# A change to a kernel

A Trainium2 kernel in Tile. Each change is traced through the code before it is run; then its result is given, and at the end why.

## The inputs

From the reference program:

~~~python
D_MODEL = 1024
BATCH = 1
SEQ = 512
DEPTH = 2
A_HEADS = 8
A_HEAD_DIM = 64
IDX_HEADS = 8
IDX_DIM = 64
TOPK_MAX = 256
B_HEADS = 8
Q_RANK = 256
KV_RANK = 128
NOPE_DIM = 64
ROPE_DIM = 32
V_DIM = 64
ROPE_THETA = 10000.0
NUM_BUCKETS = 32
MAX_DISTANCE = 128
D_FF = 2816
CONV_WIDTH = 3
Q_BLOCK = 128
LN_EPS = 1e-5
RMS_EPS = 1e-6
DEEPNORM_ALPHA = (2 * DEPTH) ** 0.25
DEEPNORM_BETA = (8 * DEPTH) ** -0.25
A_WIDTH = A_HEADS * A_HEAD_DIM
B_WIDTH = B_HEADS * V_DIM
SPLIT_SIZES = (A_WIDTH, A_WIDTH, A_WIDTH, IDX_HEADS * IDX_DIM, IDX_DIM, IDX_HEADS,
               Q_RANK, KV_RANK, ROPE_DIM, D_MODEL, D_MODEL)
IN_WIDTH = sum(SPLIT_SIZES)
CHUNK = 64
N_A_LAYERS = DEPTH // 2
N_B_LAYERS = DEPTH - N_A_LAYERS
RET_HEADS = 8
RET_QK_DIM = D_MODEL // RET_HEADS
RET_V_DIM = 2 * RET_QK_DIM
RET_QK_WIDTH = RET_HEADS * RET_QK_DIM
RET_WIDTH = RET_HEADS * RET_V_DIM
RET_IN_WIDTH = 2 * RET_QK_WIDTH + 2 * RET_WIDTH
DIFF_HEADS = 8
DIFF_V_DIM = 2 * DIFF_HEAD_DIM
EPS = 1e-6
def setup_inputs(seed=0):
    out = dict(first_inputs(seed))
    for name, value in second_inputs(seed + 1).items():
        if name != "x":
            out[name + "_2"] = value
    return out
def setup_inputs(seed=0):
    import zlib
    import numpy as np
    out = dict(_drawn_inputs(seed))
    spreads = {}
    factors = {'rel_bias': 8.0,
     'b_ada': 4.835,
     'q_norm_g': 8.0,
     'kv_norm_g': 8.0,
     'conv_b': 8.0,
     'kv_norm_2': 3.154,
     'lam_q2_2': 25.488,
     'lam_k2_2': 200.0,
     'sub_norm_b_2': 119.314,
     'lam_k1_2': 4.104}
    for name, (base, spread) in spreads.items():
        noise = np.random.default_rng([zlib.crc32(name.encode()), seed]).standard_normal(out[name].shape)
        drawn = base * np.exp(spread * noise) if base else spread * noise
        out[name] = jnp.asarray(drawn.astype(out[name].dtype))
    for name, factor in factors.items():
        out[name] = (out[name] * factor).astype(out[name].dtype)
    return out
~~~

## The kernel

This version passes the check below. Parts that the changes do not touch are left out, as marked.

~~~python
import math
from contextlib import ExitStack
import numpy as np
import concourse.bass as bass
import concourse.tile as tile
from concourse import mybir
from concourse._compat import with_exitstack
F32 = mybir.dt.float32
F32R = mybir.dt.float32r
I32 = mybir.dt.int32
BF16 = mybir.dt.bfloat16
AF = mybir.ActivationFunctionType
ALU = mybir.AluOpType
P = 128
S = 512
D = 1024
KD = D // P
NT = S // P
DEPTH = 2
HEADS = 8
D_FF = 2816
NF = D_FF // P
BUCKETS = 32
TOPK = 128
ALPHA = (2 * DEPTH) ** 0.25
LN_EPS = 1e-5
RMS_EPS = 1e-6
RAW, RING = 2, 3
NEG = -1e30
TAKEN = -1e38
LAMBDA_INIT = 0.8 - 0.6 * math.exp(-0.3 * (DEPTH - 1))
_VECS = [("c", KD)]
# ... lines 33 to 40 left out
NV = _o
def _t5_thresholds():
    n = np.arange(0, 512)
    ratio = np.log(np.maximum(n, 1) / 16.0) / math.log(8.0)
    bucket = np.where(n < 16, n, np.minimum(16 + np.floor(ratio * 16 + 1e-9).astype(np.int64), BUCKETS - 1))
    return [int(np.argmax(bucket >= b)) for b in range(BUCKETS)]
# ... lines 47 to 81 left out
def kernel_body(ctx: ExitStack, tc: tile.TileContext, A: dict, out: bass.AP, upto=99, probe=None):
    nc = tc.nc
    const = ctx.enter_context(tc.tile_pool(name="const", bufs=1))
    wp = ctx.enter_context(tc.tile_pool(name="wp", bufs=RING))
    big = ctx.enter_context(tc.tile_pool(name="big", bufs=8))
    mid = ctx.enter_context(tc.tile_pool(name="mid", bufs=1))
    tiny = ctx.enter_context(tc.tile_pool(name="tiny", bufs=24))
    psum = ctx.enter_context(tc.tile_pool(name="psum", bufs=2, space=bass.MemoryType.PSUM))
    dram = ctx.enter_context(tc.tile_pool(name="dram", bufs=1, space=bass.MemoryType.DRAM))
    count = [0]
    def nm(s):
        count[0] += 1
        return f"{s}_{count[0]}"
    slots = {"t": 20, "l": 5, "pT": 10, "d": 8, "ada": 4, "acc": 2}
    def m_t(shape=(P, S), dt=F32, tag="t"):
        return mid.tile(list(shape), dt, tag=tag, name=nm(tag), bufs=slots[tag])
    def d_t(shape=(P, S), dt=F32):
        return m_t(shape, dt, "d")
    def from_dram(src, n=S, tag="d"):
        t = m_t(tag=tag)
        nc.sync.dma_start(t[:, :n], src)
        return t[:, :n] if n < S else t
    def spill(t):
        d = dram.tile([P, S], F32, name=nm("keep"))
        nc.gpsimd.dma_start(d, t)
        return d
    def b_t(shape=(P, 4, S), dt=F32R):
        return big.tile(list(shape), dt, tag="b", name=nm("b"))
    banks = {"pj": 3, "lg": 2, "tr": 2, "po": 1}
    def ps_t(shape=(P, S), tag="pj"):
        return psum.tile(list(shape), F32, tag=tag, name=nm(tag), bufs=banks[tag])
    def all_banks():
        t = [ps_t(tag=tag) for tag in ("tr", "tr", "pj", "pj", "pj", "lg", "lg", "po")]
        return [t[2 * i:2 * i + 2] for i in range(NT)]
    class Feed:
        def __init__(self):
            self.q = []
        def add(self, *gens):
            self.q += gens
        def tick(self, n=1):
            while n and self.q:
                try:
                    next(self.q[0])
                    n -= 1
                except StopIteration:
                    self.q.pop(0)
        def until(self, done):
            while not done():
                assert self.q
                self.tick()
        def flush(self):
            while self.q:
                self.tick()
    bg = Feed()
    def s_t(shape):
        return tiny.tile(list(shape), F32, tag="s", name=nm("s"))
    act = nc.scalar.activation
    vts = nc.vector.tensor_scalar
    vtt = nc.vector.tensor_tensor
    stt = nc.vector.scalar_tensor_tensor
    def f(ap):
        return ap.bitcast(F32)
    def split_sb(src, hi, lo):
        act(hi, src, AF.Copy)
        vtt(lo, src, f(hi), op=ALU.subtract)
    def split_new(src, tag="t"):
        n = src.shape[-1]
        hi, lo = m_t(dt=F32R, tag=tag)[:, :n], m_t(dt=F32R, tag=tag)[:, :n]
        split_sb(src, hi, lo)
        return hi, lo
    def mm3(ps, parts, start=True, stop=True):
        n = 3 * len(parts)
        i = 0
        for a, b in ((0, 2), (0, 3), (1, 2)):
            for p in parts:
                nc.tensor.matmul(ps, lhsT=p[a], rhs=p[b], start=start and i == 0, stop=stop and i == n - 1)
                i += 1
    def wload(src, n=1024):
        raw = wp.tile([P, 1024], F32, tag="raw", name=nm("raw"), bufs=RAW)
        nc.sync.dma_start(raw[:, :n], src)
        hi = wp.tile([P, 1024], F32R, tag="hi", name=nm("hi"))
        lo = wp.tile([P, 1024], F32R, tag="lo", name=nm("lo"))
        split_sb(raw[:, :n], hi[:, :n], lo[:, :n])
        return hi, lo
    def proj_T(hT, w, n=P):
        ps = ps_t()
        mm3(ps[:n], [(w[0][:, k * n:(k + 1) * n], w[1][:, k * n:(k + 1) * n], hT[0][k // 4][:, k % 4, :],
                      hT[1][k // 4][:, k % 4, :]) for k in range(KD)])
        return ps
    def proj_g(hT, src, done):
        w, ps = wload(src), ps_t()
        for n, (a, b) in enumerate(((0, 0), (0, 1), (1, 0))):
            for k in range(KD):
                nc.tensor.matmul(ps, lhsT=w[a][:, k * P:(k + 1) * P], rhs=hT[b][k // 4][:, k % 4, :],
                                 start=n == 0 and k == 0, stop=n == 2 and k == KD - 1)
            yield
        done(ps)
    def cload(name, src, shape, dt=F32):
        t = const.tile(list(shape), dt, tag=name, name=name)
        nc.scalar.dma_start(t, src)
        return t
    ident = cload("ident", A["ident"], [P, P])
    vec = cload("vec", A["vec"], [P, NV])
    small = cload("small", A["small"], [P, 4])
    tri = cload("tri", A["tri"], [P, S])
    def V(name):
        o, w = VOFF[name]
        return vec[:, o:o + w]
    ones_f = const.tile([P, 2], F32, tag="ones_f", name="ones_f")
    nc.vector.memset(ones_f, 1.0)
    ones = const.tile([P, 2], F32R, tag="ones", name="ones")
    nc.vector.tensor_copy(ones, ones_f)
    mhalf = const.tile([P, 4], F32, tag="mhalf", name="mhalf")
    nc.vector.memset(mhalf, -0.5)
    def rows(src, n):
        return bass.AP(tensor=src.tensor, offset=src.offset, ap=[[0, P], [1, n]])
    def rsqrt(var, eps, n, mul=1.0):
        v = s_t([P, 4])
        vts(v[:, :n], var, mul, eps, op0=ALU.mult, op1=ALU.add)
        r = s_t([P, 4])
        nc.gpsimd.tensor_tensor(r[:, :n], v[:, :n], mhalf[:, :n], op=ALU.pow)
        return r
    silu_c = const.tile([P, KD], F32, tag="silu_c", name="silu_c")
    act(silu_c, V("c"), AF.Silu)
    mod = {}
    def mod_acc(l, i, early, out):
        acc = [m_t(tag="acc"), m_t(tag="acc")]
        for k in range(KD):
            src = A["w_ada"][l, k * P:(k + 1) * P, i * D:(i + 1) * D]
            if early:
                raw = wp.tile([P, 1024], F32, tag="raw", name=nm("raw"), bufs=RAW)
                nc.sync.dma_start(raw, src)
                part = [raw[:, q * S:(q + 1) * S] for q in range(2)]
            else:
                part = [m_t(tag="ada") for q in range(2)]
                for q in range(2):
                    nc.sync.dma_start(part[q], src[:, q * S:(q + 1) * S])
            for q in range(2):
                if k == 0:
                    vts(acc[q], part[q], silu_c[:, 0:1], None, op0=ALU.mult)
                else:
                    stt(acc[q], part[q], silu_c[:, k:k + 1], acc[q], op0=ALU.mult, op1=ALU.add)
            yield
        out += [split_new(t) for t in acc]
        yield
        yield
    def mod_cols(l, i, early=False):
        acc = []
        yield from mod_acc(l, i, early, acc)
        ps = ps_t([P, KD, 2])
        for k in range(KD):
            c = slice((k % 4) * P, (k % 4 + 1) * P)
            for a in range(2):
                nc.tensor.matmul(ps[:, k, :], lhsT=acc[k // 4][a][:, c], rhs=ones, start=a == 0, stop=a == 1)
        r = const.tile([P, KD], F32, tag=f"mod{i}", name=nm("mod"))
        vtt(r, ps[:, :, 0], V(f"b_ada{l}")[:, i * KD:(i + 1) * KD], op=ALU.add)
        mod[l, i] = r
    def mod_row(l, i, scale):
        acc = []
        yield from mod_acc(l, i, False, acc)
        d = dram.tile([1, D], F32, name=nm("row"))
        for q in range(2):
            brow = m_t(tag="ada")
            o = i * D + q * S
            nc.sync.dma_start(brow[0:1, :], A["b_ada"][l:l + 1, o:o + S])
            ps = ps_t()
            for a in range(2):
                nc.tensor.matmul(ps[0:2], lhsT=ones, rhs=acc[q][a], start=a == 0, stop=a == 1)
            g = m_t()
            vtt(g[0:1], ps[0:1], brow[0:1], op=ALU.add)
            vts(g[0:1], g[0:1], scale, None, op0=ALU.mult)
            nc.gpsimd.dma_start(d[0:1, q * S:(q + 1) * S], g[0:1])
        mod[l, i] = d[0]
    def to_T(z, tt, outs):
        for q in range(2):
            ps = ps_t([P, 4, P], "tr")
            for k in range(4):
                nc.tensor.transpose(ps[:, k, :], z[q][:, k * P:(k + 1) * P], ident)
            cols = slice(tt * P, (tt + 1) * P)
            for a, b, hT in outs:
                hf = m_t([P, 4, P], tag="l")
                for k in range(4):
                    c = q * 4 + k
                    if k % 2:
                        act(hf[:, k, :], ps[:, k, :], AF.Identity, scale=a[:, c:c + 1],
                            bias=0.0 if b is None else b[:, c:c + 1])
                    elif b is None:
                        vts(hf[:, k, :], ps[:, k, :], a[:, c:c + 1], None, op0=ALU.mult)
                    else:
                        vts(hf[:, k, :], ps[:, k, :], a[:, c:c + 1], b[:, c:c + 1], op0=ALU.mult, op1=ALU.add)
                split_sb(hf, hT[0][q][:, :, cols], hT[1][q][:, :, cols])
    def new_hT():
        return [b_t(), b_t()], [b_t(), b_t()]
    def position_tables():
        pI = m_t(dt=I32)
        nc.sync.dma_start(pI, rows(A["positions"], S))
        pf = m_t()
        nc.vector.tensor_copy(pf, pI)
        rI = m_t(dt=I32)
        vtt(rI, pI, pI[:, 0:1].to_broadcast([P, S]), op=ALU.subtract)
        rel = m_t()
        nc.vector.tensor_copy(rel, rI)
        ang = m_t()
        vts(ang, pf, small[:, 1:2], None, op0=ALU.mult)
        tabs = []
        big_ = 12582912.0
        c1, c2 = 6.28125, float(np.float32(0.00193500518798828125))
        c3 = float(np.float32(2 * math.pi - c1 - c2))
        for turn, add in ((0.25, math.pi / 2), (0.0, 0.0)):
            k = m_t()
            vts(k, ang, 1.0 / (2 * math.pi), turn, op0=ALU.mult, op1=ALU.add)
            vts(k, k, big_, None, op0=ALU.add)
            vts(k, k, -big_, None, op0=ALU.add)
            r = m_t()
            stt(r, k, -c1, ang, op0=ALU.mult, op1=ALU.add)
            stt(r, k, -c2, r, op0=ALU.mult, op1=ALU.add)
            stt(r, k, -c3, r, op0=ALU.mult, op1=ALU.add)
            vts(r, r, add, 3.1415925, op0=ALU.add, op1=ALU.min)
            vts(r, r, -3.1415925, None, op0=ALU.max)
            t = const.tile([P, S], F32, tag=f"rope{len(tabs)}", name=f"rope{len(tabs)}")
            act(t, r, AF.Sin)
            tabs.append(t)
        vts(tabs[1], tabs[1], small[:, 2:3], None, op0=ALU.mult)
        return rel, tabs[0], tabs[1]
    bias_d = dram.tile([HEADS, S, S], F32, name="bias_d")
    def rel_bias(rel):
        rb = V("relb")
        dl = s_t([P, 8])
        vtt(dl, rb[:, 0:8], rb[:, 8:16], op=ALU.subtract)
        vts(dl, dl, 8.0, None, op0=ALU.mult)
        dh, dr = [s_t([P, 8]).bitcast(F32R) for _ in range(2)]
        nc.vector.tensor_copy(dh, dl)
        vtt(dr, dl, f(dh), op=ALU.subtract)
        tabs = [m_t([P, 4, P], F32R) for _ in range(2)]
        zero = m_t([P, 4, P], tag="ada")
        nc.vector.memset(zero, 0.0)
        for t, d in zip(tabs, (dh, dr)):
            nc.vector.tensor_copy(t, zero)
            for g in range(4):
                for q in range(4):
                    c = g * 32 + q * 8
                    nc.vector.tensor_copy(t[q * 32:(q + 1) * 32, g, c:c + 8], f(d)[q * 32:(q + 1) * 32, :])
        thr = const.tile([P, P], F32, tag="thr", name="thr")
        for q in range(4):
            r = slice(q * 32, (q + 1) * 32)
            vts(thr[r], rel[r, q::4], small[r, 0:1], None, op0=ALU.subtract)
        for s in range(S // 16):
            n = (s // 8 + 1) * P
            ps = ps_t(tag="lg")
            for g in range(4):
                m = m_t(dt=F32R, tag="pT")
                vts(m[:, :n], rel[:, :n], thr[:, s * 4 + g:s * 4 + g + 1], None, op0=ALU.is_le)
                for i in range(2):
                    nc.tensor.matmul(ps[:, :n], lhsT=tabs[i][:, g, :], rhs=m[:, :n], start=g == 0 and i == 0,
                                     stop=g == 3 and i == 1)
            o = m_t(tag="ada")
            act(o[:, :n], ps[:, :n], AF.Copy)
            dst = bass.AP(tensor=bias_d.tensor, offset=bias_d.offset + s * 16 * S,
                          ap=[[S, 16], [S * S, HEADS], [1, n]])
            nc.gpsimd.dma_start(dst, o[:, :n])
            yield
    def softmax_rows(ps, mask, n, scale, l=None):
        l = m_t(tag="l") if l is None else l
        mx = s_t([P, 1])
        nc.vector.tensor_tensor_reduce(l[:, :n], ps[:, :n], mask, scale=-scale, scalar=3e38, op0=ALU.add,
                                       op1=ALU.min, accum_out=mx)
        sm = s_t([P, 1])
        act(l[:, :n], l[:, :n], AF.Exp, bias=mx, scale=-1.0, accum_out=sm)
        return l, sm
    def recip(x):
        r = s_t([P, 1])
        nc.vector.reciprocal(r, x)
        return r
    def new_pT(g):
        return [[m_t([P, 2, 256], F32R, "pT") for _ in range(2)] for _ in range(g + 1)]
    def p_to_T(p, i, pT):
        ps = ps_t([P, 4, P], "tr")
        for j in range(i + 1):
            nc.tensor.transpose(ps[:, j, :], p[:, j * P:(j + 1) * P], ident)
        c = slice((i % 2) * P, (i % 2 + 1) * P)
        for g in range(i // 2 + 1):
            m = min(2, i + 1 - 2 * g)
            hi, lo = [t[:, :m, c] for t in pT[g]]
            src = ps[:, 2 * g:2 * g + m, :]
            act(hi, src, AF.Copy)
            vtt(lo, src, f(hi), op=ALU.subtract)
    def attend(prep, vst, mask, scale, y, tick):
        units = [(h, i) for h in range(HEADS) for i in range(NT)]
        qk, soft, pT, po, masks = {0: prep(0)}, {}, {}, {}, {}
        for n in range(-2, len(units) + 6):
            if 0 <= n + 2 < len(units):
                masks[n + 2] = mask(*units[n + 2])
            if 0 <= n < len(units):
# ... lines 375 to 383 left out
                p, sm = softmax_rows(ps, m[0], w, scale, m[1])
                act(p[:, :w], p[:, :w], AF.Copy, scale=recip(sm))
                soft[n] = p
            if 0 <= n - 3 < len(units):
# ... lines 388 to 391 left out
            if 0 <= n - 5 < len(units) and units[n - 5][1] % 2:
                h, i = units[n - 5]
                g = i // 2
                if g == 0:
                    po[h] = ps_t(tag="po")
                w = pT.pop((h, g))
                for st in range(2 * g + 2):
                    o = P if st == 2 * g + 1 else 0
                    for a in range(2):
                        nc.tensor.matmul(po[h][:, g * 256 + o:(g + 1) * 256], lhsT=vst[h // 4][:, st, h % 4, :, :],
                                         rhs=w[st // 2][a][:, st % 2, o:], start=st == 0 and a == 0,
                                         stop=st == 2 * g + 1 and a == 1)
                if g == 1:
                    if h % 2 == 0:
                        y[h // 2] = m_t()
                    t = m_t(tag="l")
                    act(t[0:64], po[h][64:128], AF.Copy)
                    vtt(y[h // 2][(h % 2) * 64:(h % 2) * 64 + 64], po[h][0:64], t[0:64], op=ALU.add)
            if n >= 0:
                tick()
    def v_stack(vst, ps, tt):
        for g in range(2):
            src = ps[:, g * 256:(g + 1) * 256].rearrange("p (h d) -> p h d", h=4)
            act(vst[g][:, tt, :, 0, :], src, AF.Copy)
            vtt(vst[g][:, tt, :, 1, :], src, f(vst[g][:, tt, :, 0, :]), op=ALU.subtract)
    def new_vst():
        return [b_t([P, 4, 4, 2, 64]) for _ in range(2)]
    def mixer(l, hT, tabs):
        cosr, sinr = tabs
        if probe:
            probe("@misc", None)
        bg.tick(2)
        w = wload(A["w_in"][l, 0])
        ps = proj_T(hT, w)
        ik = m_t(dt=F32R), m_t(dt=F32R)
        for o in (0, 64):
            act(ik[0][o:o + 64], ps[0:64], AF.Copy)
            vtt(ik[1][o:o + 64], ps[0:64], f(ik[0][o:o + 64]), op=ALU.subtract)
        ms = m_t()
        act(ms[64:128], ps[64:128], AF.Copy)
        psw = ps_t([P, NT, 32], "tr")
        for tt in range(NT):
            nc.tensor.transpose(psw[:, tt, :], ms[64:96, tt * P:(tt + 1) * P], ident[64:96, 64:96])
        iw = const.tile([P, NT, 8], F32, tag="iw", name=nm("iw"))
        vts(iw, psw[:, :, 16:24], HEADS ** -0.5, None, op0=ALU.mult)
        t1, t2 = m_t(), m_t()
        vtt(t1[64:80], ms[64:80], cosr[64:80], op=ALU.mult)
        vtt(t2[64:80], ps[96:112], sinr[64:80], op=ALU.mult)
        vtt(t1[64:80], t1[64:80], t2[64:80], op=ALU.add)
# ... lines 441 to 443 left out
        vtt(t3[96:112], t3[96:112], t4[96:112], op=ALU.subtract)
        nc.sync.dma_start(t1[80:96], t3[96:112])
        krt = m_t(dt=F32R)
        kr = krt[0:32], krt[32:64]
        split_sb(t1[64:96], kr[0], kr[1])
        if probe:
            probe(f"kr{l}", f(kr[0]))
        def norm_T(psl, gname, width, tick):
            raw = []
            for ps in psl:
                r = m_t()
                act(r, ps, AF.Copy)
                raw.append(r)
            n = len(raw)
            rT = []
            ss = s_t([P, 4 * n])
            for i, r in enumerate(raw):
                ps = ps_t([P, NT, P], "tr")
                for tt in range(NT):
                    nc.tensor.transpose(ps[:, tt, :], r[:, tt * P:(tt + 1) * P], ident)
                o = m_t([P, NT, P])
                for tt in range(NT):
                    sq = m_t()
                    act(sq[:, :P], ps[:, tt, :], AF.Square, accum_out=ss[:, i * 4 + tt:i * 4 + tt + 1])
                act(o, ps, AF.Copy)
                rT.append(o)
                tick()
            tot = ss[:, 0:4]
            if n == 2:
# ... lines 473 to 476 left out
            for i, o in enumerate(rT):
                for tt in range(NT):
                    vts(o[:, tt, :], o[:, tt, :], rs[:, tt:tt + 1], None, op0=ALU.mult)
                ps = ps_t([P, NT, P], "tr")
                for tt in range(NT):
                    nc.tensor.transpose(ps[:, tt, :], o[:, tt, :], ident)
                g = V(gname)[:, i:i + 1]
                nf = m_t([P, NT, P])
                act(nf, ps, AF.Copy, scale=g)
                hi, lo = d_t(dt=F32R), d_t(dt=F32R)
                split_sb(nf.rearrange("p a b -> p (a b)"), hi, lo)
                res.append((hi, lo))
                tick()
            return res
        bg.tick(2)
        if probe:
            probe("@idx", None)
        sc = [None] + [m_t() for _ in range(3)]
        for j in range(4):
            bg.tick(3)
            w = wload(A["w_in"][l, 4 + j])
            ps = proj_T(hT, w)
            iq = m_t(dt=F32R), m_t(dt=F32R)
            act(iq[0], ps, AF.Copy)
            vtt(iq[1], ps, f(iq[0]), op=ALU.subtract)
            for h in (2 * j, 2 * j + 1):
                hr = slice((h % 2) * 64, (h % 2) * 64 + 64)
                for i in range(1, NT):
                    n = (i + 1) * P
                    c = slice(i * P, n)
                    ps = ps_t(tag="lg")
                    mm3(ps[:, :n], [(iq[0][hr, c], iq[1][hr, c], ik[0][hr, :n], ik[1][hr, :n])])
                    r = m_t()
                    act(r[:, :n], ps[:, :n], AF.Relu, scale=0.125)
                    if h == 0:
                        vts(sc[i][:, :n], r[:, :n], iw[:, i, 0:1], None, op0=ALU.mult)
                    else:
                        stt(sc[i][:, :n], r[:, :n], iw[:, i, h:h + 1], sc[i][:, :n], op0=ALU.mult, op1=ALU.add)
        sel = [tri[:, S - P:]]
        for i in range(1, NT):
            sel.append(const.tile([P, (i + 1) * P], BF16, tag=f"sel{i}", name=nm("sel")))
        def topk():
# ... lines 519 to 523 left out
            for _ in range(TOPK // 8):
                for i in range(1, NT):
# ... lines 526 to 528 left out
                    nc.vector.match_replace(sc[i][:, :n], m8, sc[i][:, :n], TAKEN)
                    yield
            for i in range(1, NT):
                n = (i + 1) * P
                vts(sel[i], sc[i][:, :n], 0.1 * TAKEN, NEG, op0=ALU.is_gt, op1=ALU.mult)
        feed = Feed()
        def gate(j, a, out):
            def done(ps):
                th = m_t()
                act(th, ps, AF.Tanh, scale=0.5)
                out[j] = spill(th)
            return proj_g(hT, A["w_in"][l, 20 + 2 * j + a], done)
        ta, tb = {}, {}
        feed.add(*[gate(j, 0, ta) for j in range(KD)])
        top = Feed()
        top.add(topk())
        def tick_t():
            top.tick(6)
            feed.tick(3)
        if probe:
            probe("@norm", None)
        w = wload(A["w_in"][l, 1])
        psk = proj_T(hT, w)
        psq = []
        for c in (2, 3):
            bg.tick(2)
            top.tick(3)
            w = wload(A["w_in"][l, c])
            psq.append(proj_T(hT, w))
        ckv = norm_T([psk], f"kvn{l}", 128, tick_t)[0]
        cq = norm_T(psq, f"qn{l}", 256, tick_t)
        if probe:
            probe(f"ckv{l}", f(ckv[0]))
            probe(f"cq{l}", f(cq[0][0]))
        while feed.q or top.q:
            tick_t()
        if probe:
            probe("@mla", None)
        yb = {}
        wv = wload(A["w_uv"][l], S)
        vst = new_vst()
        for tt in range(NT):
            ps = ps_t()
            c = slice(tt * P, (tt + 1) * P)
            mm3(ps, [(ckv[0][:, c], ckv[1][:, c], wv[0][:, :S], wv[1][:, :S])])
            v_stack(vst, ps, tt)
        wr = [wload(A["w_uqr"][l, a], S) for a in range(2)]
        qr = []
        for g in range(2):
            pss = []
            for o in range(2):
                ps = ps_t()
                c = slice((o * 2 + g) * P, (o * 2 + g + 1) * P)
                mm3(ps, [(wr[a][0][:, c], wr[a][1][:, c], cq[a][0], cq[a][1]) for a in range(2)])
                pss.append(ps)
            t, u = m_t(), m_t(tag="l")
            vtt(t, pss[0], cosr, op=ALU.mult)
            vtt(u, pss[1], sinr, op=ALU.mult)
            vtt(t, t, u, op=ALU.add)
            qr.append(t)
        nope = {}
        def prep_b(h):
            j, o = divmod(h, 2)
            if o == 0:
                w = split_new(from_dram(A["w_nope"][l, j], 384))
                for b in range(2):
                    ps = ps_t()
                    if b:
                        mm3(ps, [(w[0][:, (a + 1) * P:(a + 2) * P], w[1][:, (a + 1) * P:(a + 2) * P], cq[a][0], cq[a][1])
                                 for a in range(2)])
                    else:
                        mm3(ps, [(w[0][:, :P], w[1][:, :P], ckv[0], ckv[1])])
                    t = m_t()
                    act(t, ps, AF.Copy)
                    nope[b] = t
            r = slice(o * 64, o * 64 + 64)
            k = m_t(dt=F32R), m_t(dt=F32R)
            split_sb(nope[0][r], k[0][0:64], k[1][0:64])
# ... lines 607 to 632 left out
        def qk_a(j):
            qka[j] = []
            for a in range(2):
                def done(ps):
                    t = m_t(dt=F32R), m_t(dt=F32R)
                    act(t[0], ps, AF.Copy)
                    vtt(t[1], ps, f(t[0]), op=ALU.subtract)
                    qka[j].append(t)
                yield from proj_g(hT, A["w_in"][l, 8 + 2 * j + a], done)
# ... lines 642 to 648 left out
        def branch(a, y, done):
            hi, lo = b_t(), b_t()
            for j in range(4):
                split_sb(y[j], hi[:, j, :], lo[:, j, :])
            for jj in range(4):
                w = wload(A["w_branch"][l, a, jj])
                for j in range(2):
                    ps = ps_t()
                    mm3(ps, [(w[0][:, (j * 4 + k) * P:(j * 4 + k + 1) * P], w[1][:, (j * 4 + k) * P:(j * 4 + k + 1) * P],
                              hi[:, k, :], lo[:, k, :]) for k in range(4)])
                    done(2 * jj + j, ps)
                    yield
        ya = {}
        mb = {}
        def done_b(j, ps):
            th = from_dram(tb[j], tag="t")
            stt(th, th, 1.0, ps, op0=ALU.add, op1=ALU.mult)
            mb[j] = spill(th)
        feed.add(qk_a(1), qk_a(2), qk_a(3), branch(1, yb, done_b))
        bg.add(mod_row(l, 2, 0.5), mod_cols(l, 3), mod_cols(l, 4))
        def prep_a(h):
            j, o = divmod(h, 2)
            feed.until(lambda: len(qka.get(j, [])) == 2)
            hr = slice(o * 64, o * 64 + 64)
            return [(t[0][hr], t[1][hr]) for t in qka[j]]
        def mask_a(h, i):
            n = (i + 1) * P
            b = d_t()[:, :n]
            nc.scalar.dma_start(b, bias_d[h, i * P:n, :n])
            nc.gpsimd.tensor_tensor(b[:, :n], b[:, :n], sel[i], op=ALU.add)
            return b[:, :n], b
        def tick_a():
            feed.tick(1)
            bg.tick(1)
# ... lines 683 to 690 left out
        def done_a(j, ps):
            th, m = from_dram(ta[j]), from_dram(mb[j])
            stt(th, th, 1.0, ps, op0=ALU.add, op1=ALU.mult)
            vtt(th, th, m, op=ALU.add)
            split_sb(th, merged[j // 4 * 2][:, j % 4, :], merged[j // 4 * 2 + 1][:, j % 4, :])
        for _ in branch(0, ya, done_a):
            pass
        return [(merged[j // 4 * 2][:, j % 4, :], merged[j // 4 * 2 + 1][:, j % 4, :]) for j in range(KD)]
    def bcast_row(src):
        return [from_dram(rows(src[q * S:(q + 1) * S], S)) for q in range(2)]
    def residual(xo, y, gB):
        r = []
        for q in range(2):
            x = from_dram(xo[q])
            t = m_t()
            vtt(t, y[q], gB[q], op=ALU.mult)
            stt(t, x, ALPHA, t, op0=ALU.mult, op1=ALU.add)
            r.append(t)
        return r
    def layer_norm(t, eps=LN_EPS):
        st = s_t([P, 2, 6])
        for q in range(2):
            nc.vector.bn_stats(st[:, q, :], t[q])
        mv = s_t([P, 2])
        nc.vector.bn_aggr(mv, st)
        r = rsqrt(mv[:, 1:2], eps, 1)
        nm_ = s_t([P, 1])
        stt(nm_, mv[:, 0:1], -1.0, r[:, 0:1], op0=ALU.mult, op1=ALU.mult)
        for q in range(2):
            act(t[q], t[q], AF.Identity, scale=r[:, 0:1], bias=nm_)
    def gain_shift(z, gB, bB):
        for q in range(2):
            nc.gpsimd.tensor_tensor(z[q], z[q], gB[q], op=ALU.mult)
            nc.gpsimd.tensor_tensor(z[q], z[q], bB[q], op=ALU.add)
    def affine(l, which, sh, sc):
        g, b = V(f"{which}_g{l}"), V(f"{which}_b{l}")
        a = const.tile([P, KD], F32, tag="aff_a", name=nm("aff_a"), bufs=2)
        c = const.tile([P, KD], F32, tag="aff_b", name=nm("aff_b"), bufs=2)
        stt(a, sc, 1.0, g, op0=ALU.add, op1=ALU.mult)
        stt(c, sc, 1.0, b, op0=ALU.add, op1=ALU.mult)
        vtt(c, c, sh, op=ALU.add)
        return a, c
    def out_proj(lhs, src, nk, consume, tail=3):
        pss = all_banks()
        def go_(k, x, w, tt):
            c = slice(tt * P, (tt + 1) * P)
            for n, (a, b) in enumerate(((0, 0), (0, 1), (1, 0))):
                for q in range(2):
                    nc.tensor.matmul(pss[tt][q], lhsT=x[a][:, c], rhs=w[b][:, q * S:(q + 1) * S],
                                     start=k == 0 and n == 0, stop=k == nk - 1 and n == 2)
        for k in range(nk - tail):
            w, x = wload(src(k)), lhs(k)
            for tt in range(NT):
                go_(k, x, w, tt)
        ops = [(k, lhs(k), wload(src(k))) for k in range(nk - tail, nk)]
        for tt in range(NT):
            for k, x, w in ops:
                go_(k, x, w, tt)
            consume(tt, pss[tt])
    def rms_scale(z, x):
        ss = s_t([P, 2])
        for q in range(2):
            act(m_t(), x[q], AF.Square, accum_out=ss[:, q:q + 1])
        tot = s_t([P, 1])
        vtt(tot, ss[:, 0:1], ss[:, 1:2], op=ALU.add)
        r = rsqrt(tot, RMS_EPS, 1, mul=1.0 / D)
        for q in range(2):
            vts(z[q], x[q], r[:, 0:1], None, op0=ALU.mult)
    xr = [[A["x"][tt * P:(tt + 1) * P, q * S:(q + 1) * S] for q in range(2)] for tt in range(NT)]
    if probe:
        probe("@mod0", None)
    rel, cosr, sinr = position_tables()
    bg.add(mod_cols(0, 1, True), mod_cols(0, 0, True))
    bg.flush()
    sc1, sh1 = mod[0, 1], mod[0, 0]
    a0 = const.tile([P, KD], F32, tag="a0", name="a0")
    vts(a0, sc1, 1.0, None, op0=ALU.add)
    hT = new_hT()
    bg.add(rel_bias(rel))
    bg.tick(12)
    for tt in range(NT):
        to_T([from_dram(t) for t in xr[tt]], tt, [(a0, sh1, hT)])
    if probe:
        probe("hT", f(hT[0][0][:, 0, :]))
        probe("cosr", cosr)
        probe("sinr", sinr)
    if upto <= 0:
        return
    for l in range(DEPTH):
        merged = mixer(l, hT, (cosr, sinr))
        if probe:
            probe(f"merged{l}", f(merged[0][0]))
        if upto <= 1:
            return
        if probe:
            probe("@wout", None)
        g1, sh2, sc2 = mod[l, 2], mod[l, 3], mod[l, 4]
        a, b = affine(l, "ln1", sh2, sc2)
        gT, gB, bB = bcast_row(g1), bcast_row(A["ln_rows"][l, 0]), bcast_row(A["ln_rows"][l, 1])
        new = [None] * NT
        hT = new_hT()
        def mixed(tt, ps):
            z = residual(xr[tt], ps, gT)
            layer_norm(z)
            to_T(z, tt, [(a, b, hT)])
            gain_shift(z, gB, bB)
            new[tt] = [spill(t) for t in z]
        out_proj(lambda k: merged[k], lambda k: A["w_out"][l, k * P:(k + 1) * P], KD, mixed)
        xr = new
        if probe:
            probe(f"x1_{l}", xr[0][0])
        aT = [t[:, k, :] for t in [b_t(dt=F32) for _ in range(4)] for k in range(4)] + [m_t() for _ in range(NF - 16)]
        cw, cb = V(f"cw{l}"), V(f"cb{l}")
        bg.add(mod_row(l, 5, 1.0))
        if l + 1 < DEPTH:
            bg.add(mod_cols(l + 1, 0), mod_cols(l + 1, 1))
        if probe:
            probe("@up", None)
        for j in range(NF):
            uu = []
            for a_ in range(2):
                bg.tick()
                ps = proj_T(hT, wload(A["w_up"][l, 2 * j + a_]))
                c = 2 * j + a_
                u = m_t(tag="l")
                act(u, ps, AF.Identity, scale=cw[:, 3 * c + 2:3 * c + 3], bias=cb[:, c:c + 1])
                for d in (1, 2):
                    stt(u[:, d:], ps[:, :S - d], cw[:, 3 * c + 2 - d:3 * c + 3 - d], u[:, d:], op0=ALU.mult,
                        op1=ALU.add)
                uu.append(u)
            act(uu[0], uu[0], AF.Silu)
            vtt(aT[j], uu[0], uu[1], op=ALU.mult)
        if probe:
            probe(f"aT{l}", aT[0])
        bg.flush()
        g2 = mod[l, 5]
        if l + 1 < DEPTH:
            sh1, sc1 = mod[l + 1, 0], mod[l + 1, 1]
        if probe:
            probe("@down", None)
        last = l + 1 == DEPTH
        if not last:
            a, b = affine(l, "ln2", sh1, sc1)
        gT, gB, bB = bcast_row(g2), bcast_row(A["ln_rows"][l, 2]), bcast_row(A["ln_rows"][l, 3])
        new = [None] * NT
        hT = new_hT()
        def fed(tt, ps):
            z = residual(xr[tt], ps, gT)
            layer_norm(z)
            if not last:
                to_T(z, tt, [(a, b, hT)])
            gain_shift(z, gB, bB)
            new[tt] = [spill(t) for t in z]
            if last:
                rms_scale(z, z)
                to_T(z, tt, [(V("pre0"), None, hT)])
        out_proj(lambda k: split_new(aT[k], "pT"), lambda k: A["w_down"][l, k * P:(k + 1) * P], NF, fed)
        xr = new
        if probe:
            probe(f"x2_{l}", xr[0][0])
        if upto <= 2 + l:
            return
    def rope_split(ps, cos, sin, half):
        t1, t2 = m_t(tag="acc"), m_t(tag="ada")
        vtt(t1, ps, cos, op=ALU.mult)
        for o in range(0, P, 2 * half):
            vtt(t2[o:o + half], ps[o + half:o + 2 * half], sin[o:o + half], op=ALU.mult)
            vtt(t2[o + half:o + 2 * half], ps[o:o + half], sin[o + half:o + 2 * half], op=ALU.mult)
        vtt(t1, t1, t2, op=ALU.add)
        hi, lo = m_t(dt=F32R), m_t(dt=F32R)
        split_sb(t1, hi, lo)
        return hi, lo
    cos2 = [const.tile([P, S], F32, tag=f"rope{i}", name=nm("rope2")) for i in range(2)]
    for i in range(2):
        nc.sync.dma_start(cos2[i], A["rope2"][i])
    if probe:
        probe("@ret", None)
    goT = []
    for h in range(HEADS):
        qk = [rope_split(proj_T(hT, wload(A["w_in_a"][h, a])), cos2[0], cos2[1], 64) for a in range(2)]
        vh = [(m_t([P, 2, 256], F32R), m_t([P, 2, 256], F32R)) for _ in range(2)]
        sg = [m_t([P, 2, 256]) for _ in range(2)]
        for which in range(2):
            pv = [ps_t([P, 2, 256]) for _ in range(2)]
            ws = [wload(A["w_in_a"][h, 2 + 2 * which + kk]) for kk in range(2)]
            for tt in range(NT):
                c = slice(tt * P, (tt + 1) * P)
                for kk in range(2):
                    mm3(pv[tt // 2][:, tt % 2, :],
                        [(hT[0][kk][:, k, c], hT[1][kk][:, k, c], ws[kk][0][:, k * 256:(k + 1) * 256],
                          ws[kk][1][:, k * 256:(k + 1) * 256]) for k in range(4)], start=kk == 0, stop=kk == 1)
            for g in range(2):
                if which == 0:
                    act(vh[g][0], pv[g], AF.Copy)
                    vtt(vh[g][1], pv[g], f(vh[g][0]), op=ALU.subtract)
                else:
                    act(sg[g], pv[g], AF.Silu)
        dec = from_dram(A["decay"][h])
        sT = b_t(), b_t()
        for j in range(NT):
            n = S - j * P
            ps = ps_t(tag="lg")
            c = slice(j * P, (j + 1) * P)
            mm3(ps[:, :n], [(qk[1][0][:, c], qk[1][1][:, c], qk[0][0][:, j * P:], qk[0][1][:, j * P:])])
            t = m_t()
            vtt(t[:, :n], ps[:, :n], dec[:, :n], op=ALU.mult)
            split_sb(t[:, :n], sT[0][:, j, j * P:], sT[1][:, j, j * P:])
        po = [ps_t([P, 2, 256], t) for t in ("po", "lg")]
        mv = s_t([P, NT, 2])
        for i in range(NT):
            c = slice(i * P, (i + 1) * P)
            o = po[i // 2][:, i % 2, :]
            mm3(o, [(sT[0][:, j, c], sT[1][:, j, c], vh[j // 2][0][:, j % 2, :], vh[j // 2][1][:, j % 2, :])
                    for j in range(i + 1)])
            st = s_t([P, 6])
            nc.vector.bn_stats(st, o)
            nc.vector.bn_aggr(mv[:, i, :], st)
        r = rsqrt(mv[:, :, 1], RMS_EPS, 4)
        pst = [ps_t(tag="tr"), ps_t(tag="tr")]
        for g in range(2):
            t = m_t([P, 2, 256])
# ... lines 912 to 940 left out
    if probe:
        probe("@outa", None)
    hk, hq = new_hT(), new_hT()
    new = [None] * NT
    def between(tt, z):
        new[tt] = [spill(t) for t in z]
        y = [m_t(), m_t()]
        rms_scale(y, z)
        to_T(y, tt, [(V("kvnorm"), None, hk), (V("pre1"), None, hq)])
    normed_out(lambda k: split_new(from_dram(goT[k]), "pT"), lambda k: A["w_out_a"][k * P:(k + 1) * P], 16,
               A["post"][0], between)
    xr = new
    if probe:
        probe("x3", xr[0][0])
    if upto <= 4:
        return
    if probe:
        probe("@diff", None)
    cos3 = [const.tile([P, S], F32, tag=f"rope{i}", name=nm("rope3")) for i in range(2)]
    for i in range(2):
        nc.sync.dma_start(cos3[i], A["rope2"][2 + i])
    blk = const.tile([P, S], F32, tag="tri", name="blk")
    nc.sync.dma_start(blk, A["blk"])
    lamb = m_t([P, 4, 64])
    nc.sync.dma_start(lamb.rearrange("p a d -> p (a d)"), rows(A["lam"], 256))
    pr = m_t([P, 2, 64])
    vtt(pr, lamb[:, 0::2, :], lamb[:, 1::2, :], op=ALU.mult)
    sm = s_t([P, 2])
    nc.vector.tensor_reduce(sm, pr, axis=mybir.AxisListType.X, op=ALU.add)
    ex = s_t([P, 2])
    act(ex, sm, AF.Exp)
    nlam = const.tile([P, 1], F32, tag="lam", name="nlam")
    stt(nlam, ex[:, 1:2], -LAMBDA_INIT, ex[:, 0:1], op0=ALU.add, op1=ALU.subtract)
    subg = const.tile([P, 1], F32, tag="subg", name="subg")
    vts(subg, V("sub"), 0.5 * (1.0 - LAMBDA_INIT), None, op0=ALU.mult)
    go, ready = {}, {}
    def prep_d(h):
        k, q, gt, v = [], [], m_t(), []
        yield from proj_g(hk, A["w_b"][h, 0], lambda ps: k.extend(rope_split(ps, cos3[0], cos3[1], 32)))
        vT = m_t(tag="acc")
        yield from proj_g(hk, A["w_b"][h, 1], lambda ps: act(vT, ps, AF.Copy))
        ps = ps_t([P, NT, P], "tr")
        for tt in range(NT):
            nc.tensor.transpose(ps[:, tt, :], vT[:, tt * P:(tt + 1) * P], ident)
        for g in range(2):
            t = m_t([P, 2, 2, P], F32R)
            act(t[:, :, 0, :], ps[:, 2 * g:2 * g + 2, :], AF.Copy)
            vtt(t[:, :, 1, :], ps[:, 2 * g:2 * g + 2, :], f(t[:, :, 0, :]), op=ALU.subtract)
            v.append(t)
        yield from proj_g(hq, A["w_b"][h, 2], lambda ps: q.extend(rope_split(ps, cos3[0], cos3[1], 32)))
        def gate(ps):
            act(gt, ps, AF.Tanh, scale=0.5)
            stt(gt, gt, 1.0, ps, op0=ALU.add, op1=ALU.mult)
        yield from proj_g(hq, A["w_b"][h, 3], gate)
        ready[h] = k, q, v, gt
    def rows_d(h, i):
        k, q, _, _ = ready[h]
        n = (i + 1) * P
        c = slice(i * P, n)
        pp = []
        for a in range(2):
            hr = slice(a * 64, a * 64 + 64)
            ps = ps_t(tag="lg")
            mm3(ps[:, :n], [(q[0][hr, c], q[1][hr, c], k[0][hr, :n], k[1][hr, :n])])
            pp.append(softmax_rows(ps, blk[:, S - n:], n, 0.125))
        (p0, s0), (p1, s1) = pp
        nc.vector.reciprocal(state[h][0][:, i:i + 1], s0)
        cf = s_t([P, 1])
        stt(cf, recip(s1), nlam, s0, op0=ALU.mult, op1=ALU.mult)
        stt(p0[:, :n], p1[:, :n], cf, p0[:, :n], op0=ALU.mult, op1=ALU.add)
        return p0
    def values_d(h, g, w):
        v, o, ss = ready[h][2], state[h][1], state[h][2]
        ps = ps_t([P, 2, 2, P], "po")
        for i in (2 * g, 2 * g + 1):
            for j in range(i + 1):
                for a in range(2):
                    nc.tensor.matmul(ps[:, i % 2], lhsT=w[j // 2][a][:, j % 2, (i % 2) * P:(i % 2 + 1) * P],
                                     rhs=v[j // 2][:, j % 2], start=j == 0 and a == 0, stop=j == i and a == 1)
        t = m_t([P, 2, P], tag="ada")
# ... lines 1021 to 1027 left out
        vtt(ss, ss, r0, op=ALU.mult)
        vtt(ss, ss, r0, op=ALU.mult)
        r = rsqrt(ss, RMS_EPS, NT, mul=1.0 / P)
        vtt(r, r, r0, op=ALU.mult)
        ps = ps_t([P, NT, P], "tr")
# ... lines 1033 to 1062 left out
    def store(tt, z):
        for q in range(2):
            nc.sync.dma_start(out[tt * P:(tt + 1) * P, q * S:(q + 1) * S], z[q])
# ... lines 1066 to 1068 left out
_IN_W = [512, 512, 512, 512, 64, 8, 256, 128, 32, D, D]
def _cols(w, cols):
    w = w[:, cols]
    return np.ascontiguousarray(w.reshape(-1, P, w.shape[1]).transpose(1, 0, 2).reshape(P, -1))
def _layout(x):
# ... lines 1074 to 1086 left out
        part = [_cols(w, t) for t in tiles]
# ... lines 1088 to 1134 left out
    def col(v):
        return np.ascontiguousarray(v.reshape(-1, P).T)
# ... lines 1137 to 1148 left out
    vec["relb"] = np.tile(np.concatenate([rb, np.concatenate([np.zeros((1, HEADS), rb.dtype), rb[:-1]])], axis=1),
# ... lines 1150 to 1153 left out
def kernel(**inputs):
# ... lines 1155 to 1160 left out
    for name, a in laid.items():
        arrays[f"in_{name}_dram"] = a
        aps[name] = nc.dram_tensor(f"in_{name}_dram", a.shape, mybir.dt.from_np(a.dtype), kind="ExternalInput").ap()
    out = nc.dram_tensor("out_0_dram", (S, D), F32, kind="ExternalOutput").ap()
# ... lines 1165 to 1169 left out
~~~

## The check

Each version is built for the chip and then run in the instruction-level simulator with its race detector on. The run must end, and the outputs must be finite and agree with the reference within bounds. A version can fail by a data race, a semaphore race, a deadlock, NaN or inf, wrong values, a read of memory that it has not written, or a refusal by the build. The simulator fills memory that was never written with NaN and refuses most reads of bytes that still belong to an earlier tile. Tile gives a tile its slot at its first write; tiles of one tag take their slots in the order in which the code first writes them, while other ready work may be reordered; a deadlock over slots is found when the kernel is built.

## Change 1, to the kernel above

~~~diff
--- before.py
+++ after.py
@@ -176,6 +176,16 @@
                                  start=n == 0 and k == 0, stop=n == 2 and k == KD - 1)
             yield
         done(ps)
+    def proj_first(hT, srcs, by_k=False):
+        ws, pss = [wload(src) for src in srcs], [ps_t() for _ in srcs]
+        for g in range(2):
+            for w, ps in zip(ws, pss):
+                t = slice(0, S) if by_k else slice(g * 256, (g + 1) * 256)
+                ks = range(4 * g, 4 * g + 4) if by_k else range(KD)
+                mm3(ps[:, t], [(w[0][:, k * P:(k + 1) * P], w[1][:, k * P:(k + 1) * P], hT[0][k // 4][:, k % 4, t],
+                                hT[1][k // 4][:, k % 4, t]) for k in ks],
+                    start=not by_k or g == 0, stop=not by_k or g == 1)
+        return pss
     def cload(name, src, shape, dt=F32):
         t = const.tile(list(shape), dt, tag=name, name=name)
         nc.scalar.dma_start(t, src)
@@ -204,18 +214,13 @@
     silu_c = const.tile([P, KD], F32, tag="silu_c", name="silu_c")
     act(silu_c, V("c"), AF.Silu)
     mod = {}
-    def mod_acc(l, i, early, out):
+    def mod_acc(l, i, out):
         acc = [m_t(tag="acc"), m_t(tag="acc")]
         for k in range(KD):
             src = A["w_ada"][l, k * P:(k + 1) * P, i * D:(i + 1) * D]
-            if early:
-                raw = wp.tile([P, 1024], F32, tag="raw", name=nm("raw"), bufs=RAW)
-                nc.sync.dma_start(raw, src)
-                part = [raw[:, q * S:(q + 1) * S] for q in range(2)]
-            else:
-                part = [m_t(tag="ada") for q in range(2)]
-                for q in range(2):
-                    nc.sync.dma_start(part[q], src[:, q * S:(q + 1) * S])
+            part = [m_t(tag="ada") for q in range(2)]
+            for q in range(2):
+                nc.sync.dma_start(part[q], src[:, q * S:(q + 1) * S])
             for q in range(2):
                 if k == 0:
                     vts(acc[q], part[q], silu_c[:, 0:1], None, op0=ALU.mult)
@@ -225,20 +230,22 @@
         out += [split_new(t) for t in acc]
         yield
         yield
-    def mod_cols(l, i, early=False):
-        acc = []
-        yield from mod_acc(l, i, early, acc)
-        ps = ps_t([P, KD, 2])
-        for k in range(KD):
+    def col_sums(ps, acc):
+        for k in range(ps.shape[1]):
             c = slice((k % 4) * P, (k % 4 + 1) * P)
             for a in range(2):
                 nc.tensor.matmul(ps[:, k, :], lhsT=acc[k // 4][a][:, c], rhs=ones, start=a == 0, stop=a == 1)
+    def mod_cols(l, i):
+        acc = []
+        yield from mod_acc(l, i, acc)
+        ps = ps_t([P, KD, 2])
+        col_sums(ps, acc)
         r = const.tile([P, KD], F32, tag=f"mod{i}", name=nm("mod"))
         vtt(r, ps[:, :, 0], V(f"b_ada{l}")[:, i * KD:(i + 1) * KD], op=ALU.add)
         mod[l, i] = r
     def mod_row(l, i, scale):
         acc = []
-        yield from mod_acc(l, i, False, acc)
+        yield from mod_acc(l, i, acc)
         d = dram.tile([1, D], F32, name=nm("row"))
         for q in range(2):
             brow = m_t(tag="ada")
@@ -421,8 +428,7 @@
         if probe:
             probe("@misc", None)
         bg.tick(2)
-        w = wload(A["w_in"][l, 0])
-        ps = proj_T(hT, w)
+        ps, *ps_iq = proj_first(hT, [A["w_in"][l, c] for c in (0, 4, 5)], by_k=l == 0)
         ik = m_t(dt=F32R), m_t(dt=F32R)
         for o in (0, 64):
             act(ik[0][o:o + 64], ps[0:64], AF.Copy)
@@ -494,8 +500,7 @@
         sc = [None] + [m_t() for _ in range(3)]
         for j in range(4):
             bg.tick(3)
-            w = wload(A["w_in"][l, 4 + j])
-            ps = proj_T(hT, w)
+            ps = ps_iq[j] if j < 2 else proj_T(hT, wload(A["w_in"][l, 4 + j]))
             iq = m_t(dt=F32R), m_t(dt=F32R)
             act(iq[0], ps, AF.Copy)
             vtt(iq[1], ps, f(iq[0]), op=ALU.subtract)
@@ -545,6 +550,7 @@
         def tick_t():
             top.tick(6)
             feed.tick(3)
+            bg.tick(1)
         if probe:
             probe("@norm", None)
         w = wload(A["w_in"][l, 1])
@@ -562,6 +568,7 @@
             probe(f"cq{l}", f(cq[0][0]))
         while feed.q or top.q:
             tick_t()
+        bg.flush()
         if probe:
             probe("@mla", None)
         yb = {}
@@ -760,16 +767,56 @@
     if probe:
         probe("@mod0", None)
     rel, cosr, sinr = position_tables()
-    bg.add(mod_cols(0, 1, True), mod_cols(0, 0, True))
-    bg.flush()
-    sc1, sh1 = mod[0, 1], mod[0, 0]
-    a0 = const.tile([P, KD], F32, tag="a0", name="a0")
-    vts(a0, sc1, 1.0, None, op0=ALU.add)
+    xin = []
+    for g in range(2):
+        t = b_t([P, 2, D], F32)
+        nc.sync.dma_start(t, A["x"][g * 256:(g + 1) * 256].rearrange("(j p) c -> p j c", p=P))
+        xin.append(t)
+    bg.add(rel_bias(rel))
+    xT = [b_t(dt=F32) for _ in range(2)]
+    for tt in range(NT):
+        for q in range(2):
+            ps = ps_t([P, 4, P], "tr")
+            for k in range(4):
+                c = q * S + k * P
+                nc.tensor.transpose(ps[:, k, :], xin[tt // 2][:, tt % 2, c:c + P], ident)
+            act(xT[q][:, :, tt * P:(tt + 1) * P], ps, AF.Copy)
+            bg.tick(1)
+    w0 = []
+    for q in range(2):
+        acc = wp.tile([P, 2, S], F32, tag="hi", name=nm("acc"))
+        for kk in range(4):
+            t = b_t([P, 2, 2, S], F32)
+            for j in range(2):
+                k = 2 * kk + j
+                src = A["w_ada"][0, k * P:(k + 1) * P, 0:2 * D].rearrange("p (s h c) -> p s h c", s=2, h=2)
+                nc.sync.dma_start(t[:, j], src[:, :, q, :])
+                if k == 0:
+                    vts(acc, t[:, j], silu_c[:, 0:1], None, op0=ALU.mult)
+                else:
+                    stt(acc, t[:, j], silu_c[:, k:k + 1], acc, op0=ALU.mult, op1=ALU.add)
+        w0.append(acc)
+    ab = []
+    for q in range(2):
+        hi = wp.tile([P, 2, S], F32R, tag="hi", name=nm("acc_hi"))
+        lo = wp.tile([P, 2, S], F32R, tag="lo", name=nm("acc_lo"))
+        split_sb(w0[q], hi, lo)
+        ps = ps_t([P, 8, 2])
+        col_sums(ps, [(hi[:, i, :], lo[:, i, :]) for i in range(2)])
+        t = const.tile([P, 2, 4], F32, tag=f"ab{q}", name=nm("ab"))
+        for i in range(2):
+            vtt(t[:, i, :], ps[:, 4 * i:4 * i + 4, 0], V("b_ada0")[:, i * KD + 4 * q:i * KD + 4 * q + 4], op=ALU.add)
+        vts(t[:, 1, :], t[:, 1, :], 1.0, None, op0=ALU.add)
+        ab.append(t)
     hT = new_hT()
-    bg.add(rel_bias(rel))
-    bg.tick(12)
-    for tt in range(NT):
-        to_T([from_dram(t) for t in xr[tt]], tt, [(a0, sh1, hT)])
+    for q in range(2):
+        for k in range(4):
+            x = xT[q][:, k, :]
+            if k % 2:
+                act(x, x, AF.Identity, scale=ab[q][:, 1, k:k + 1], bias=ab[q][:, 0, k:k + 1])
+            else:
+                vts(x, x, ab[q][:, 1, k:k + 1], ab[q][:, 0, k:k + 1], op0=ALU.mult, op1=ALU.add)
+            split_sb(x, hT[0][q][:, k, :], hT[1][q][:, k, :])
     if probe:
         probe("hT", f(hT[0][0][:, 0, :]))
         probe("cosr", cosr)
@@ -806,12 +853,13 @@
             bg.add(mod_cols(l + 1, 0), mod_cols(l + 1, 1))
         if probe:
             probe("@up", None)
+        first = proj_first(hT, [A["w_up"][l, c] for c in range(3)])
         for j in range(NF):
             uu = []
             for a_ in range(2):
                 bg.tick()
-                ps = proj_T(hT, wload(A["w_up"][l, 2 * j + a_]))
                 c = 2 * j + a_
+                ps = first[c] if c < 3 else proj_T(hT, wload(A["w_up"][l, c]))
                 u = m_t(tag="l")
                 act(u, ps, AF.Identity, scale=cw[:, 3 * c + 2:3 * c + 3], bias=cb[:, c:c + 1])
                 for d in (1, 2):
@@ -867,7 +915,8 @@
         probe("@ret", None)
     goT = []
     for h in range(HEADS):
-        qk = [rope_split(proj_T(hT, wload(A["w_in_a"][h, a])), cos2[0], cos2[1], 64) for a in range(2)]
+        pqk = proj_first(hT, [A["w_in_a"][h, a] for a in range(2)])
+        qk = [rope_split(ps, cos2[0], cos2[1], 64) for ps in pqk]
         vh = [(m_t([P, 2, 256], F32R), m_t([P, 2, 256], F32R)) for _ in range(2)]
         sg = [m_t([P, 2, 256]) for _ in range(2)]
         for which in range(2):
@@ -976,9 +1025,14 @@
     go, ready = {}, {}
     def prep_d(h):
         k, q, gt, v = [], [], m_t(), []
-        yield from proj_g(hk, A["w_b"][h, 0], lambda ps: k.extend(rope_split(ps, cos3[0], cos3[1], 32)))
         vT = m_t(tag="acc")
-        yield from proj_g(hk, A["w_b"][h, 1], lambda ps: act(vT, ps, AF.Copy))
+        if h == 0:
+            pss = proj_first(hk, [A["w_b"][0, a] for a in range(2)])
+            k.extend(rope_split(pss[0], cos3[0], cos3[1], 32))
+            act(vT, pss[1], AF.Copy)
+        else:
+            yield from proj_g(hk, A["w_b"][h, 0], lambda ps: k.extend(rope_split(ps, cos3[0], cos3[1], 32)))
+            yield from proj_g(hk, A["w_b"][h, 1], lambda ps: act(vT, ps, AF.Copy))
         ps = ps_t([P, NT, P], "tr")
         for tt in range(NT):
             nc.tensor.transpose(ps[:, tt, :], vT[:, tt * P:(tt + 1) * P], ident)
~~~

### Trace

1. Hunks, in order.
- `proj_first`: up to three `wload` (tags raw, hi, lo) and three "pj" banks; groups split by token half or by k half.
- `mod_acc` drops `early`; `col_sums` split out; `mod_cols`, `mod_row` calls adjusted.
- `mixer`: chunks 0, 4, 5 through `proj_first`; `ps_iq` read in the j loop; `bg.tick(1)` in `tick_t`; `bg.flush()`.
- Prologue: `xin`, `xT`, eight `t` tiles (tag "b"), `acc`, `acc_hi` (tag "hi"), `acc_lo`, `ab`, in-place affine into `hT`; `bg.tick(12)` becomes eight `bg.tick(1)`.
- `first` for w_up chunks 0 to 2; `pqk` in retention; the `h == 0` path of `prep_d`.

2. PSUM flags in `proj_first`. With `by_k` false: g=0 writes columns 0:256 with start on the first of 24 matmuls, then g=1 writes 256:512 with its own start. Does the second start damage the first half? The Trainium skill, "PSUM — Partial Sum Buffer", states that a first matmul clears the written-bits of the bank, not the data, and warns of two groups open at once. `stop=not by_k or g == 1` ends group 0 before group 1 is issued, and matmuls complete in program order, so the half keeps its sums. With `by_k` true: g=0 starts on k 0 to 3, g=1 adds k 4 to 7 without start; the three tiles are live together in separate banks, so no other start touches the bits.

3. Slots in `proj_first`. Three `wload` take hi and lo slots 3 of `RING` = 3, held to g=1. Raw has 2 slots, each freed by `split_sb`, so the third load only waits for the first split. "pj" needs 3 of 3.

4. Does holding `ps_iq` block another "pj" user? Between `proj_first` and j=1 `bg` is ticked. Layer 0: `bg` holds `rel_bias`, which uses "lg", "pT", "ada". Layer 1: `bg.flush()` after the up loop emptied it. At j=2 `proj_T` takes the bank freed by the reads of `ps` for `ik`, `ms`, `t2`. Omitted lines 441 to 443 lie inside this window and are not traced.

5. Up loop. `first` holds all three "pj" banks until c=0,1,2. `bg.tick()` at c=0,1,2 runs k=0,1,2 of `mod_row`'s `mod_acc`, tags "ada" and "acc" only; its `ps_t()` comes at the eleventh tick, c=10. `hT` here was written by `to_T` per token tile, complete under Tile's dependencies. No cycle arises.

6. Retention and `prep_d(0)`. `pqk` holds two "pj" banks; `rope_split` reads them without needing a third. `pv` then takes the third bank and a freed one. `vT = m_t(tag="acc")` is now created earlier but first written after `rope_split`, whose `t1` ("acc") is dead after `split_sb`. At most two "acc" tiles live, and `slots["acc"]` is 2.

7. Tag "b", 8 slots. `xin` [P,2,1024] and `t` [P,2,2,512] are 8192 bytes each, equal to [P,4,512]. Order of first writes: xin0, xin1, xT0, xT1, eight `t`, four `hT`. `xin` is dead after the transposes; each `t` is dead after its two accumulations. At the end xT 2 plus hT 4 makes 6 live.

8. Tag "hi", 3 slots, prologue. First writes: acc0, acc1, acc_hi0 fill all three. acc_hi1 needs a slot: acc0 is last read by `vtt(lo, src, f(hi), op=ALU.subtract)` for q=0, which needs only acc_lo0 ("lo" is empty). So acc0 frees and acc_hi1 proceeds. [P,2,512] is 4096 bytes, the slot size. The three `wload` of the mixer wait for acc1, acc_hi0, acc_hi1, all freed by `col_sums`, which does not depend on the mixer.

9. Values of `ab`. `src` columns 0:2048 split as s (0 shift, 1 scale), h, c; `src[:, :, q, :]` gives both s for half q. `col_sums` on [P,8,2]: k=0 uses `acc[0]` columns 0:128, k=5 uses `acc[1]` 128:256, k=7 `acc[1]` 384:512. So `ps[:, 4*i:4*i+4, 0]` is mod i for chunks 4q to 4q+3, matching `b_ada0[i*KD+4*q ...]`. `+1.0` lands on index 1, the scale, as `a0` did. Each two-matmul group closes before the next start. `xT[q][:, k, :]` holds features q·512+k·128, so `ab[q][:, :, k]` is the right column. `xin[tt // 2][:, tt % 2]` is token tile tt by `(j p)`.

10. Operands. `stt(acc, t[:, j], ..., acc)` has two SBUF inputs, both from partition 0, shape [P,2,512]. The DMAs are F32 to F32 on the sync queue, no cast. `hi`, `lo` of `col_sums` are F32R, written by `split_sb`. The `act` out of "tr" writes an SBUF view [P,4,128]. All four token blocks of `xT` are written before the affine. Residual still reads `xr`.

11. Tag "t", 20 slots, with `rel_bias` delayed. It needs 32 ticks; `rel` and two `tabs` stay live until then. Before: 12 + 2+2+12+4 = 32, done inside the psq loop. After: 8 + 2+2+12 = 24 by the j loop, 28 after psq, then four `tick_t` calls in `norm_T` (two for `ckv`, two in the first loop for `cq`) reach 32. Does the longer life overflow? Live at the norm: rel, tabs 3, sc 3, krt 1 = 7. `cq` norm: raw 2, `o`, `sq`, plus a gate's `th` freed by `spill`, about 13 at most. In the j loop the three were live before too: ik 2, sc 3, krt, iq 2, r gives 12. Both under 20.

12. Does `bg.tick(1)` in `tick_t` close a cycle with "pj"? psk, psq0, psq1 hold three banks; the gate's `proj_g` waits for psk, freed by `act(r, ps, AF.Copy)` before the first tick. `rel_bias` adds "lg" matmuls on PE, fed by `vts` into "pT" (10 slots) and drained by `act(o...)` into "ada". "lg" is idle after the j loop and "ada" has no long-lived tile after `zero`. In the prologue the ticks use "lg" while transposes use "tr". `bg.flush()` finishes every write to `bias_d` before `mask_a` reads it in the later attention.

13. Removed blocks. The early `mod_cols(0, 0/1)` set `mod[0, 0]`, `mod[0, 1]`; the printed loop reads only `mod[l, 2..5]` and `mod[l + 1, 0..1]`. `a0` and the first `to_T` had no other printed reader. Space grows by two small `ab` tiles and loses `a0`. The omitted parts of `attend`, `topk` and the driver of `prep_d` are not traced.

14. No fault was found. The tightest points are the full "hi" ring in step 8, closed by the q=0 `vtt` that frees acc0, and the three held "pj" banks in step 5, closed by `mod_acc` yielding ten times before any `ps_t()`. The riskiest new access is the second start in a shared bank, closed by `stop=not by_k or g == 1`. The version is expected to pass.

Verdict before the run: it passes the check (chance of passing: 77 in 100).

### Result

The version passed the check.

## Why change 1 passed

A near version produced NaN or inf:

~~~text
NonfiniteError: bias_d_91 has 24576 nan elements, 50%
~~~

From that version to this one:

~~~diff
--- before.py
+++ after.py
@@ -551,4 +551,5 @@
             top.tick(6)
             feed.tick(3)
+            bg.tick(1)
         if probe:
             probe("@norm", None)
@@ -568,4 +569,5 @@
         while feed.q or top.q:
             tick_t()
+        bg.flush()
         if probe:
             probe("@mla", None)
@@ -780,4 +782,5 @@
                 nc.tensor.transpose(ps[:, k, :], xin[tt // 2][:, tt % 2, c:c + P], ident)
             act(xT[q][:, :, tt * P:(tt + 1) * P], ps, AF.Copy)
+            bg.tick(1)
     w0 = []
     for q in range(2):
~~~

The weak place is the number of ticks `rel_bias` receives before `mask_a` reads `bias_d`. The rule comes from the code: the generator writes 16 query rows per tick, `range(S // 16)` needs 32 ticks, and a trip that has not been traced before the read is not a write that the read can wait on.

The change removed `bg.tick(12)`. This version gives 8 ticks in the transpose loop, then 2 + 2 + 12 + 4 in `mixer`, 28 in all; `bg.tick(1)` in `tick_t` supplies the last 4 inside `norm_T`, and `bg.flush()` closes any remainder before the attention.

The near version lacks those three lines and has 2 + 2 + 12 + 4 = 20 printed ticks: rows 0 to 319. The message, "bias_d_91 has 24576 nan elements, 50%", implies a read of 49152 elements, the [128, 384] block of `mask_a` at i=2, rows 256 to 383. Rows 320 to 383 give 64 × 384 = 24576, so that load is likely the reader. The original kernel was protected by `bg.tick(12)`: 12 + 20 = 32. On a chip the load would likely take stale DRAM as bias (not run).

The trace in hindsight. Two statements were false, and neither decided the result. Step 8 has acc1 freed by `col_sums`, but its last reader is the `vtt` of `split_sb(w0[q], hi, lo)` at q=1. Steps 2 and 14 credit `stop=not by_k or g == 1` with protecting the first half of the bank, but the Trainium skill, "PSUM — Partial Sum Buffer", states that the last-matmul flag has no observable effect on hardware; the half keeps its sums because all of its matmuls are issued before the second start and none follows it. Steps 11 and 12 decided it: step 11 counted 8 + 2 + 2 + 12 = 24, then 28, then 32 inside `norm_T`, though as a question of "t" slots; step 12 named `bg.flush()` as finishing `bias_d` before `mask_a`. Step 14 ranked the shared-bank start, the "hi" ring and the held "pj" banks as tightest and omitted this count, where the near version broke. Steps 4, 11, 12 and 13 rested on left-out lines in `mixer`, `norm_T`, `attend` and the driver of `prep_d`. The pass settles that the full "hi" and "pj" rings build without deadlock.

To carry over. When a change removes or moves the ticks that drive a background generator, count its yields against the ticks issued before the first read of what it writes, or find a flush between the two.
